# A change to a kernel

A Trainium2 kernel in raw Bass. Each change is traced through the code before it is run; then its result is given, and at the end why.

## The inputs

From the reference program:

~~~python
D_MODEL = 1024
BATCH = 1
SEQ = 512
DEPTH = 2
CHUNK = 64
MEM_LEN = 256
EPS = 1e-6
NEG_INF = -1e30
A_Q_HEADS = 8
A_KV_HEADS = 2
A_HEAD_DIM = 64
A_WINDOW = 128
A_WIN_CHUNKS = A_WINDOW // CHUNK
A_WIDTH = A_Q_HEADS * A_HEAD_DIM
B_HEADS = 4
B_KEY_DIM = 128
B_VAL_DIM = 128
B_WIDTH = B_HEADS * B_VAL_DIM
ROT_BASE = 10000.0
C_WIDTH = D_MODEL
C_CONV = 3
X_HEADS = 4
X_HEAD_DIM = D_MODEL // X_HEADS
EVEN_SPLITS = (A_WIDTH,
               A_KV_HEADS * A_HEAD_DIM,
               A_KV_HEADS * A_HEAD_DIM,
               A_WIDTH,
               B_HEADS * B_KEY_DIM,
               B_HEADS * B_KEY_DIM,
               B_WIDTH,
               B_WIDTH)
EVEN_IN = sum(EVEN_SPLITS)
EVEN_SPLIT_POINTS = tuple(int(p) for p in np.cumsum(EVEN_SPLITS)[:-1])
MIX_WIDTH = A_WIDTH + B_WIDTH
ODD_IN = 4 * C_WIDTH
N_EVEN = (DEPTH + 1) // 2
N_ODD = DEPTH // 2
DEPTH_2 = 1
POOL_WINDOWS = (2, 4, 8, 16)
POOL_GROUPS = 4
POOL_GROUP_DIM = D_MODEL // 8
MLA_HEADS = 8
def setup_inputs(seed=0):
    out = dict(first_inputs(seed))
    for name, value in second_inputs(seed + 1).items():
        if name != "x":
            out[name + "_2"] = value
    return out
def setup_inputs(seed=0):
    import zlib
    import numpy as np
    out = dict(_drawn_inputs(seed))
    spreads = {}
    factors = {'e_norm': 3.01,
     'e_sink': 64.0,
     'o_norm': 2.917,
     'o_conv_b': 3.846,
     'c_norm': 8.0,
     'c_mem_norm': 8.0,
     'gate_b_2': 6.28,
     'q_norm_g_2': 5.214,
     'kv_norm_g_2': 5.827,
     'mem_norm_g_2': 8.0,
     'b_router_group_2': 64.0,
     'b_router_expert_2': 31.384,
     'pool_scale_2': 8.0,
     'ffn_norm_g_2': 4.813}
    for name, (base, spread) in spreads.items():
        noise = np.random.default_rng([zlib.crc32(name.encode()), seed]).standard_normal(out[name].shape)
        drawn = base * np.exp(spread * noise) if base else spread * noise
        out[name] = __import__('jax').numpy.asarray(drawn.astype(out[name].dtype))
    for name, factor in factors.items():
        out[name] = (out[name] * factor).astype(out[name].dtype)
    return out
~~~

## The kernel

This version passes the check below. Parts that the changes do not touch are left out, as marked.

~~~python
from contextlib import ExitStack
import numpy as np
import concourse.bass as bass
from concourse import mybir
F32 = mybir.dt.float32
F32R = mybir.dt.float32r
I32 = mybir.dt.int32
ALU = mybir.AluOpType
ACT = mybir.ActivationFunctionType
AX = mybir.AxisListType
P = 128
T = 512
TT = T // P
D = 1024
KT = D // P
# ... lines 16 to 21 left out
BANKS = 4
# ... lines 23 to 26 left out
QUADS = EXPERTS // 4
# ... lines 28 to 55 left out
UNIT0, ACC0, RELEASE = {}, {}, []
_u = _a = _used = 0
for _name, _n, _accs, _ends in STREAM:
    UNIT0[_name], ACC0[_name] = _u, _a
# ... lines 60 to 88 left out
def build(nc, stream, x_in, mem_in, mem2_in, vectors, tables, decay, window, causal, pool_edge, positions, ident_in,
          router_w, router_b, iota_in, slot_in, before_in, w_gu, w_dn, out):
    ctx = ExitStack()
    with ctx:
# ... lines 93 to 96 left out
        X = sb("X", [P, KT, T])
        xa_hi = sb("xa_hi", [P, KT, T], F32R)
        xa_lo = sb("xa_lo", [P, KT, T], F32R)
# ... lines 100 to 102 left out
        arena = sb("arena", [P, 11264])
# ... lines 104 to 113 left out
        rck = sb("rck", [P, 4])
        nsink = sb("nsink", [P, KT])
        rcf = sb("rcf", [P, 4])
        rcq = sb("rcq", [P, 4])
# ... lines 118 to 136 left out
        ex_low = sb("ex_low", [P, KT * T])
        ex_raw = sb("ex_raw", [P, TT, D])
        def ps(name, shape):
            return ctx.enter_context(nc.psum_tensor(name, shape, F32))
        G = ps("G", [P, BANKS, T])
        S = ps("S", [P, 2, T])
        TR = ps("TR", [P, T])
        O = ps("O", [P, T])
        def V(name, j):
            return vec[:, VECTORS[name][0] + j:VECTORS[name][0] + j + 1]
# ... lines 147 to 154 left out
        lat_hi = cm_hi[:, :].rearrange("p (a b) -> p a b", a=5)
        lat_lo = cm_lo[:, :].rearrange("p (a b) -> p a b", a=5)
# ... lines 157 to 160 left out
        full = sem("acc_full")
        evac = sem("acc_evacuated")
# ... lines 163 to 166 left out
        col_full = sem("norm_cols")
        col_root = sem("norm_root")
        diag = sem("norm_diag")
        bc_full = sem("norm_bc")
# ... lines 171 to 183 left out
        dve_order = sem("dve_order")
# ... lines 185 to 244 left out
        NORMS = [("e", KT, T, KT), ("m0", KT, MEM, KT), ("c0", KT, T, KT), ("o", KT, T, KT), ("m1", KT, MEM, KT),
                 ("c1", KT, T, KT), ("fm", 2 * KT, T, KT), ("kvd", 2, T, 2), ("qd", 3, T, 3),
# ... lines 247 to 264 left out
        SU = {}
        n = 0
        for name, k in (("swa", 16), ("x0", 8), ("x1", 8), ("mla", 32), ("x2", 8)):
            SU[name] = n
# ... lines 269 to 271 left out
        for name, k in (("ag", 4), ("bg", 4), ("conv", 8), ("mla", 8), ("pool", 8), ("mem", 8)):
# ... lines 273 to 289 left out
        c_gl, c_gs, c_y32 = A(3072, 2, T), A(4096, 2, T), A(5120, 2, T)
        RBq, RBk = A(0, T), A(512, T)
        krope = A(1024, 2, T)
        cos2, sin2 = A(2048, T), A(2560, T)
        cosq, sinq = A(3072, T), A(3584, T)
        rope_pos, rope_cos, rope_sin, rope_ang, rope_turns = A(9216, T), A(9216, T), A(9728, T), A(10240, T), A(10752, T)
        maskc = A(4096, P)
        RBf = A(4224, T)
        sumsq_f, diag_f = U[:, 7, :], U[:, 6, :]
        qrope = A(4992, 2, T)
# ... lines 300 to 305 stand in the diff
        p_y32 = A(1664, 2, T)
        pooled = [A(1664, T), A(2176, T), A(7168, T), A(10624, T)]
        m2raw, q2 = A(2816, KT, MEM), A(3072, 4, T)
        k2t, v2t = A(5120, 4, MEM), A(6144, 2, T)
        P2, PT2 = A(0, 2, T), A(1024, 4, T)
        rw = A(0, KT, 36)
        r_b, r_iota = A(288, 36), A(324, 32)
        r_lg = A(356, 4, 36)
        r_t = [A(512 + 128 * i, 4, 32) for i in range(8)]
        r_s = [A(1536 + 4 * i, 4) for i in range(16)]
        r_iota64 = A(1600, 32)
        gu_w = [[A(4096, KT, 512), ex_low[:, :].rearrange("p (k n) -> p k n", k=KT)],
# ... lines 318 to 323 left out
        before = A(10624, P)
# ... lines 325 to 327 left out
        tok_hi = xa_hi[:, :, :].rearrange("p (t a) c -> p t (a c)", t=TT)
        tok_lo = xa_lo[:, :, :].rearrange("p (t a) c -> p t (a c)", t=TT)
        sel = yb_hi[:, 0:4, :].rearrange("p a b -> p (a b)")[:, 0:TT * 2 * P].rearrange("p (t s) -> p t s", t=TT)
        wsel = U[:, 6:8, :].rearrange("p a b -> p (a b)").rearrange("p (t s) -> p t s", t=TT)
        sel_t = [yb_hi[:, 4 + i, :] for i in range(2)]
        ys_hi = mem_hi.rearrange("p a b -> p (a b)").rearrange("p (a b) -> p a b", b=T)
        ys_lo = mem_lo.rearrange("p a b -> p (a b)").rearrange("p (a b) -> p a b", b=T)
        xg = U[:, 0:4, :].rearrange("p a (b c) -> p (a b) c", c=2 * P)
        hid = [U[:, 4, i * FFN:(i + 1) * FFN] for i in range(2)]
        hid_t = [U[:, 5, i * 2 * P:(i + 1) * 2 * P] for i in range(2)]
        silu_g = [RB[:, 0:2 * P], RB[:, 2 * P:4 * P]]
        pair_bank = (O, TR)
# ... lines 340 to 346 stand in the diff
        def ret_o(h):
            return O[:, :] if h % 2 == 0 else TR[:, :]
        def ret_sums(h):
            return G[:, 2 if h < 3 else 1, :]
        def x_o(j):
# ... lines 352 to 357 stand in the diff
            sp.dma_start(vec[:, :], vectors).then_inc(vec_land, 16)
            sp.dma_start(w_ring[:, 0, :], stream[0]).then_inc(landed[0], 16)
            for f in range(KT):
                sp.dma_start(X[:, f, :], x_in[:, f, :]).then_inc(x_land[f], 16)
            sp.dma_start(ident[:, :], ident_in).then_inc(boot, 16)
            sp.dma_start(cosT, tables[0]).then_inc(boot, 16)
            sp.dma_start(sinT, tables[1]).then_inc(boot, 16)
            sp.dma_start(RBm[:, :], window).then_inc(boot, 16)
            for n in range(1, RING):
                sp.dma_start(w_ring[:, n, :], stream[IN_DRAM[n]]).then_inc(landed[n], 16)
# ... lines 368 to 380 left out
            sp.wait_ge(full, ACC0["w_out"] + KT)
# ... lines 382 to 413 left out
        def _(pool):
            nc.gpsimd.memset(ones[:, :], 1.0).then_inc(consts, 1)
            nc.gpsimd.memset(eps[:, :], EPS).then_inc(consts, 1)
            def lows(first, last):
                with pool.Fori(first // RING, last // RING) as r:
# ... lines 419 to 424 left out
        def _(act):
            act.wait_ge(consts, 2)
            state = {"high": 0}
            def highs_through(n):
                while state["high"] <= min(n, LOADED_PADDED - 1):
                    m = state["high"]
                    act.wait_ge(landed[m % RING], 16 * (m // RING + 1))
                    if m >= RING:
                        kind, value = RELEASE[m - RING]
                        act.wait_ge(full if kind == "full" else used, value)
                    nc.scalar.activation(hi_ring[:, m % RING, :], w_ring[:, m % RING, :], ACT.Copy).then_inc(high, 1)
                    state["high"] += 1
            def unit_done(name, i):
                highs_through(UNIT0[name] + i + RING)
# ... lines 439 to 448 left out
            def norm_root(name, width):
                i, _, _, n, w, _ = NB[name]
                act.wait_ge(col_full, i + 1)
                nc.scalar.activation(root[:, 0:w // P], O[:, 0:w // P], ACT.Sqrt, bias=eps[:, :],
                                     scale=1.0 / width).then_inc(col_root, 1)
# ... lines 454 to 474 left out
            def gate(acc, g, logits, result, func, bias=0.0):
                act.wait_ge(evac, acc + 1)
# ... lines 477 to 527 left out
            def mem_norm(name, raw, landed_sem, gain, beside):
                for f in range(KT):
                    norm_tile(name, f, raw[:, f, :], V(gain, f), mem_hi[:, f, :], (landed_sem, 16))
# ... lines 531 to 535 left out
            def residual(stage, norm, gain, split=True):
                for f in range(KT):
                    unit_done(stage, f)
                    norm_tile(norm, f, X[:, f, :], V(gain, f) if gain else None, xa_hi[:, f, :],
                              (evac, ACC0[stage] + f + 1))
            mem_norm("m0", Umem, mem_land[0], "m_norm0", "e_out")
            residual("e_out", "c0", "c_norm0")
            def cross(i, norm):
                for name, k in ((f"k{i}", 8), (f"v{i}a", 4), (f"v{i}b", 4), (f"q{i}", 8)):
                    for j in range(k):
                        unit_done(name, j)
                        if name[0] == "k" and j == 2:
                            norm_root(norm, D)
                base = SU[f"x{i}"]
# ... lines 550 to 553 left out
                for u in range(8):
                    hp, t = divmod(u, TT)
# ... lines 556 to 562 left out
            OB = {"x0": 8, "x1": 16, "mla": 24, "x2": 32}
# ... lines 564 to 567 left out
            norm_root("o", D)
            for f in range(KT):
                for i in range(4):
                    unit_done("conv", 4 * f + i)
# ... lines 572 to 577 left out
            for i, (dst, arg) in enumerate(((cos2, rope_cos), (sin2, rope_sin))):
# ... lines 579 to 581 left out
            for f in range(KT):
                unit_done("o1", f)
                act.wait_ge(evac, ACC0["o1"] + f + 1)
                nc.scalar.activation(xa_hi[:, f, :], X[:, f, :], ACT.Identity,
# ... lines 586 to 589 left out
                nc.scalar.activation(sq[:, 0, :], X[:, f, :], ACT.Square).then_inc(xsq, 1)
                act.wait_ge(ssq, tile0 + 2 * f)
                nc.scalar.activation(sq[:, 1, :], X[:, f, :], ACT.Square, scale=V("final1", f)).then_inc(xsq, 1)
            unit_done("kvd", 0)
            act.wait_ge(col_full, i + 1)
            nc.scalar.activation(root[:, :], O[:, 0:4], ACT.Sqrt, bias=eps[:, :], scale=1.0 / D).then_inc(fm_root, 1)
            act.wait_ge(fm_mid, 1)
            nc.scalar.activation(root[:, :], fm_ss[:, :], ACT.Sqrt, bias=eps[:, :], scale=1.0 / D).then_inc(col_root, 1)
            unit_done("kvd", 1)
            for j in range(2):
                norm_tile("kvd", j, U[:, 3 + j, :], V("kv_norm", j), lat_hi[:, 3 + j, :],
                          (evac, ACC0["kvd"] + j + 1))
            unit_done("kr", 0)
            norm_root("kvd", 256)
            for j in range(3):
# ... lines 605 to 631 stand in the diff
                    norm_root("m2", D)
                unit_done("br_mla", 2 * f)
                gate(ACC0["br_mla"] + 2 * f, GB["mla"] + f, b_gl, b_gs, ACT.Sigmoid, V("gate_b1", f))
                if 2 <= f < 6:
                    for g in (2 * f - 4, 2 * f - 3):
                        norm_tile("m2", g, m2raw[:, g, :], V("m2_norm", g), mem_hi[:, g, :], (mem_land[2], 16))
                unit_done("br_mla", 2 * f + 1)
            for g in range(4):
                high_of((y_ready, YB["pooled"] + g + 1), pooled[g], yb_hi[:, g, :])
            for g in range(4):
                unit_done("k2", g)
            for j in range(4):
                unit_done("v2", j)
            unit_done("pool_w", 0)
            for g in range(4):
                high_of((evac, ACC0["pool_w"] + g + 1), p_y32[:, g % 2, :], yb_hi[:, 4 + g, :])
            def merged_high(f):
                high_of((y_ready, YB["merged"] + f + 1), U[:, f, :], xa_hi[:, f, :])
            def branch(stage, g0, bias, last=False):
                for f in range(0, KT, 2):
                    for e in range(2):
                        unit_done(stage, f // 2 * 3 + e)
                        gate(ACC0[stage] + 2 * f + e, g0 + f + e, b_gl, b_gs, ACT.Sigmoid, V(bias, f + e))
                    if last and f == KT - 2:
                        act.wait_ge(full, ACC0[stage] + 2 * f + 2)
                        for h in range(f):
                            merged_high(h)
                    unit_done(stage, f // 2 * 3 + 2)
            branch("g_pool", GB["pool"], "gate_b0")
            for j in range(4):
                unit_done("xq", j)
            base = SU["x2"]
# ... lines 664 to 667 left out
            for u in range(8):
                hp, t = divmod(u, TT)
# ... lines 670 to 672 left out
                if u == 6:
                    unit_done("g_mem", 0)
                if t == TT - 1:
                    for e in range(2):
                        j = 2 * hp + e
                        high_of((o_full, OB["x2"] + j + 1), x2_o(j), yb_hi[:, j, :])
# ... lines 679 to 686 left out
            def raw_rows(f):
                act.wait_ge(tr_full, f + 1)
                src = (O[:, :], TR[:, :])[f % 2].rearrange("p (t n) -> p t n", t=TT)
                nc.scalar.activation(ex_raw[:, :, f * P:(f + 1) * P], src, ACT.Copy).then_inc(raw_up, 1)
            for f in range(KT):
                unit_done("w_out", f)
                norm_tile("ffn", f, X[:, f, :], None, None, (evac, ACC0["w_out"] + f + 1))
                if f:
                    raw_rows(f - 1)
            norm_root("ffn", D)
# ... lines 697 to 699 left out
            for t in range(TT):
                nc.scalar.activation(tok_hi[:, t, :], ex_raw[:, t, :], ACT.Copy, scale=rc[:, t:t + 1]).then_inc(tm_hi, 1)
# ... lines 702 to 732 left out
            def round_of(rd):
                first = rd * QUADS
# ... lines 735 to 738 left out
            def squares(again, added):
                base = NB["f2"][1] + again * KT
                for f in range(KT):
# ... lines 742 to 748 left out
                    nc.scalar.activation(sq[:, f % 2, :], X[:, f, :], ACT.Square).then_inc(xsq, 1)
# ... lines 750 to 758 left out
            for f in range(KT):
                nc.scalar.activation(U[:, f, :], X[:, f, :], ACT.Identity, scale=V("final2", f)).then_inc(gained, 1)
        @block.vector
        def _(dve):
# ... lines 763 to 765 left out
            def note(ins):
                ins.then_inc(dve_order, 1)
                state["n"] += 1
            def settle():
                dve.wait_ge(dve_order, state["n"])
            def do(ins):
                note(ins)
                settle()
# ... lines 774 to 787 left out
            def norm_cols(name, dst):
                i, _, _, n, w, _ = NB[name]
                dve.wait_ge(col_root, i + 1)
                do(nc.vector.reciprocal(dst[:, 0:w // P], root[:, 0:w // P]))
                for t in range(w // P):
                    ins = nc.vector.tensor_scalar(sq[:, 0, t * P:(t + 1) * P], ident[:, :], dst[:, t:t + 1], None,
                                                  ALU.mult)
                    if t < w // P - 1:
                        note(ins)
                ins.then_inc(diag, 1)
            def norm_bc(name, dst):
                i, w = BC[name], NB[name][4]
                dve.wait_ge(bc_full, i + 1)
                nc.vector.tensor_copy(dst[:, 0:w], TR[:, 0:w]).then_inc(rb_ready, 1)
                dve.wait_ge(rb_ready, i + 1)
# ... lines 803 to 805 left out
            def take(a):
                dve.wait_ge(full, a + 1)
            def scaled(a, dst, by, w=T, done=1):
                take(a)
                nc.vector.tensor_tensor(dst, G[:, a % BANKS, 0:w], by, ALU.mult).then_inc(evac, done)
            def by_token(a, dst, col):
                take(a)
                nc.vector.tensor_scalar(dst, G[:, a % BANKS, 0:T], col, None, ALU.mult).then_inc(evac, 1)
            def rotate_pair(a, heads, cos, sin):
# ... lines 815 to 818 left out
                nc.vector.tensor_tensor(rot4[:, 3, :], pB, cos, ALU.mult).then_inc(evac, 1)
                settle()
                dve.wait_ge(evac, a + 1)
# ... lines 822 to 827 left out
                ins.then_inc(evac, 1)
                settle()
                dve.wait_ge(evac, a + 2)
            def rotated(a, cos, sin):
                take(a)
                bank = G[:, a % BANKS, :]
# ... lines 834 to 839 left out
                ins.then_inc(evac, 1)
                settle()
                dve.wait_ge(evac, a + 1)
            def maxima(u, heads, width, scale, mask=None, mask_at=0):
# ... lines 844 to 847 left out
                else:
# ... lines 849 to 852 left out
                    part = score(u, mask_at, width)
# ... lines 854 to 857 left out
            def negative_maxima(u, width, scale, mask, sink):
                dve.wait_ge(s_full, u + 1)
                for h in range(2):
                    part = score(u, h * width, (h + 1) * width)
# ... lines 862 to 866 left out
            def normalise(u, heads, width, probs, sink=False):
                dve.wait_ge(s_exp, u + 1)
                if sink:
                    do(nc.vector.tensor_tensor(den[:, at(u), 0:heads], den[:, at(u), 0:heads],
                                               esnk[:, at(u), 0:heads], ALU.add))
                do(nc.vector.reciprocal(rcp[:, at(u), 0:heads], den[:, at(u), 0:heads]))
                for h in range(heads):
                    part = prob(probs, u, h * width, (h + 1) * width)
                    ins = nc.vector.tensor_scalar(part, part, rcp[:, at(u), h:h + 1], None, ALU.mult)
                    if h < heads - 1:
                        note(ins)
                ins.then_inc(s_norm, 1)
# ... lines 879 to 900 left out
            nc.vector.tensor_tensor(ak[64:P, 1, :], G[64:P, a % BANKS, :], RB[64:P, :], ALU.mult).then_inc(evac, 1)
# ... lines 902 to 922 left out
            def swa_y(j):
# ... lines 924 to 926 left out
                nc.vector.tensor_tensor(e_y32[:, j % 2, :], O[:, :], e_gs[:, g % 2, :], ALU.mult).then_inc(y_ready, 1)
# ... lines 928 to 984 left out
            def residual(stage, norm, gain, beside=None, also=None):
                tiles = 0
                for f in range(KT):
# ... lines 988 to 991 left out
                    nc.vector.tensor_tensor(X[:, f, :], X[:, f, :], G[:, a % BANKS, :], ALU.add).then_inc(evac, 1)
# ... lines 993 to 1052 left out
            for f in range(KT):
# ... lines 1054 to 1057 left out
                dve.wait_ge(evac, a + 3)
# ... lines 1059 to 1061 left out
                do(nc.vector.scalar_tensor_tensor(c_cv, c_z[:, 0:T], V("conv_w0", f), c_cv, ALU.mult, ALU.add))
                do(nc.vector.tensor_tensor(c_cv, c_cv, c_gb, ALU.mult))
                g = GB["conv"] + f
                scaled(a + 3, c_gl[:, g % 2, :], RB[:, :])
# ... lines 1066 to 1070 left out
            residual("o_out", "c1", "c_norm1", beside="m1")
# ... lines 1072 to 1075 left out
            do(nc.vector.tensor_scalar(sin2, sin2, V("sign2", 0), None, ALU.mult))
            i, tile0, split0 = NB["fm"][0:3]
            for f in range(KT):
                take(ACC0["o1"] + f)
                nc.vector.tensor_tensor(X[:, f, :], X[:, f, :], G[:, (ACC0["o1"] + f) % BANKS, :],
                                        ALU.add).then_inc(evac, 1)
                dve.wait_ge(xhi, split0 + f + 1)
                nc.vector.scalar_tensor_tensor(xa_lo[:, f, :], X[:, f, :], fm_gain[:, f:f + 1], xa_hi[:, f, :],
# ... lines 1084 to 1095 left out
            do(nc.vector.tensor_tensor(fm_ss[:, :], O[:, 4:8], rcf[:, :], ALU.mult))
# ... lines 1097 to 1100 left out
            for t in range(TT):
                note(nc.vector.tensor_scalar(sq[:, 0, t * P:(t + 1) * P], ident[:, :], rc[:, t:t + 1], None, ALU.mult))
            for t in range(TT):
                ins = nc.vector.tensor_scalar(diag_f[:, t * P:(t + 1) * P], ident[:, :], rcf[:, t:t + 1], None,
                                              ALU.mult)
                if t < TT - 1:
                    note(ins)
            ins.then_inc(diag, 1)
            dve.wait_ge(bc_full, i + 1)
            note(nc.vector.tensor_copy(RB[:, :], TR[:, :]))
            nc.vector.tensor_copy(RBf, O[:, :]).then_inc(rb_ready, 1)
            settle()
            dve.wait_ge(rb_ready, i + 1)
            for j in range(2):
                scaled(ACC0["kvd"] + j, U[:, 3 + j, :], RB[:, :])
                norm_tile("kvd", j, U[:, 3 + j, :], V("kv_norm", j), lat_hi[:, 3 + j, :], lat_lo[:, 3 + j, :])
            note(nc.vector.tensor_tensor(cosq, cos2, RB[:, :], ALU.mult))
            do(nc.vector.tensor_tensor(sinq, sin2, RB[:, :], ALU.mult))
            a = ACC0["kr"]
            rotated(a, cosq, sinq)
            for e in range(2):
                r = slice(64 * e, 64 * e + 64)
                note(nc.vector.tensor_tensor(krope[r, e, :], sq[r, 0, :], sq[r, 1, :], ALU.subtract))
            settle()
            norm_cols("kvd", rck)
            scaled(ACC0["qd"], U[:, 0, :], RB[:, :])
            norm_bc("kvd", RBk)
            for j in range(3):
                if j:
# ... lines 1130 to 1152 stand in the diff
                    do(nc.vector.tensor_tensor(qrope[:, e, :], sq[:, 0, :], sq[:, 1, :], ALU.subtract))
                    scaled(a + 3 * e + 1, qn[:, 2 * e, :], RBq)
                    scaled(a + 3 * e + 2, qn[:, 2 * e + 1, :], RBq, done=1 if e == 0 else 3 + half)
                def top(u):
                    t = u % TT
                    maxima(base + u, 1, P * (t + 1), 192 ** -0.5, maskc, P * t)
                def mla_low(j):
# ... lines 1160 to 1172 stand in the diff
                take(a)
                if g == 0:
                    for z in (pu, pa, pb_):
                        note(nc.vector.memset(z[:, 0:16], 0.0))
                    settle()
                scaled(a, pu[:, 16:16 + T], RB[:, :])
                dve.wait_ge(evac, a + 1)
                src = pu
                for lag in range(g + 1):
                    dst = pa if src is not pa else pb_
# ... lines 1183 to 1191 left out
            for f in range(KT):
                g = GB["mla"] + f
                a = ACC0["br_mla"] + 2 * f
                scaled(a, b_gl[:, g % 2, :], RB[:, :])
                if f == KT - 1:
                    norm_cols("m2", rcm)
                dve.wait_ge(gate_done, g + 1)
                take(a + 1)
                nc.vector.tensor_tensor(U[:, f, :], G[:, (a + 1) % BANKS, :], b_gs[:, g % 2, :],
                                        ALU.mult).then_inc(evac, 1)
                if 2 <= f < 6:
                    dve.wait_ge(mem_land[2], 16)
                    for g in (2 * f - 4, 2 * f - 3):
                        norm_tile("m2", g, m2raw[:, g, :], V("m2_norm", g), mem_hi[:, g, :], mem_lo[:, g, :])
            norm_bc("m2", RBm)
            for g in range(4):
                low_of(pooled[g], yb_hi[:, g, :], yb_lo[:, g, :], y_low)
            for j in range(4):
                scaled(ACC0["k2"] + j, k2t[:, j, :], RBm[:, :], MEM)
            for m in range(MT):
                by_token(ACC0["v2"] + m, v2t[:, m, :], rcm[:, m:m + 1])
            for g in range(4):
                a = ACC0["pool_w"] + g
                take(a)
                nc.vector.tensor_scalar(p_y32[:, g % 2, :], G[:, a % BANKS, :], V("pool_scale", g), None,
                                        ALU.mult).then_inc(evac, 1)
                low_of(p_y32[:, g % 2, :], yb_hi[:, 4 + g, :], yb_lo[:, 4 + g, :], y_low)
            def branch(stage, g0, last=False):
                for f in range(0, KT, 2):
                    a = ACC0[stage] + 2 * f
                    for e in range(2):
                        scaled(a + e, b_gl[:, (g0 + f + e) % 2, :], RB[:, :])
                    if last and f == KT - 2:
                        for h in range(f):
                            low_of(U[:, h, :], xa_hi[:, h, :], xa_lo[:, h, :], y_low)
                    for e in range(2):
                        dve.wait_ge(gate_done, g0 + f + e + 1)
                        take(a + 2 + e)
                        nc.vector.tensor_tensor(b_tmp, G[:, (a + 2 + e) % BANKS, :], b_gs[:, (g0 + f + e) % 2, :],
                                                ALU.mult).then_inc(evac, 1)
                        dve.wait_ge(evac, a + 3 + e)
# ... lines 1233 to 1258 left out
            for f in range(KT):
                a = ACC0["w_out"] + f
                take(a)
                nc.vector.tensor_tensor(X[:, f, :], X[:, f, :], G[:, a % BANKS, :], ALU.add).then_inc(evac, 1)
                dve.wait_ge(evac, a + 1)
                nc.vector.tensor_scalar(U[:, f, :], X[:, f, :], V("ffn", f), None, ALU.mult).then_inc(rt_in, 1)
# ... lines 1265 to 1353 left out
            def add(it, first, last):
                for f in range(first, last):
                    dve.wait_ge(sc_full, it * KT + (f + 1))
                    dve.wait_ge(x_add, it * KT + (f + 1))
                    nc.vector.tensor_tensor(X[:, f, :], X[:, f, :], S[:, f % 2, :], ALU.add).then_inc(x_add, 1)
# ... lines 1359 to 1367 left out
            def quad(it, r, before=True, more=True, squares=False):
# ... lines 1369 to 1380 left out
                for p in range(2):
                    dve.wait_ge(st_full, it * 2 + (p + 1))
                    nc.vector.tensor_scalar(sel_t[p], G[:, 2 + p, :], 0.0, None, ALU.is_gt).then_inc(st_ready, 1)
                    nc.vector.tensor_reduce(wslot[:, p:p + 1], G[:, 2 + p, :], AX.X, ALU.add).then_inc(ws_ready, 1)
# ... lines 1385 to 1402 left out
            def round_of(rd):
                first = rd * QUADS
# ... lines 1405 to 1431 left out
        def _(pe):
            pe.wait_ge(consts, 2)
            def mm(*args, **kw):
                return nc.tensor.matmul(*args, **kw)
            def three(out_ap, n, cols, hi, lo, first, last, weights_move=False):
                wh, wl = hi_ring[:, n % RING, cols], lo_ring[:, n % RING, cols]
                for i, (w, x) in enumerate(((wh, hi), (wh, lo), (wl, hi))):
                    a, b = (x, w) if weights_move else (w, x)
                    ins = mm(out_ap, a, b, start=first and i == 0, stop=last and i == 2)
                return ins
            def bank_free(a):
                if a >= BANKS:
                    pe.wait_ge(evac, a - BANKS + 1)
            def unit_ready(n):
                pe.wait_ge(low, n + 1)
            def tile(name, i, hi, lo, w=T, acc=None, k0=0, k=KT, part=0, ready=None):
                n = UNIT0[name] + i
                a = ACC0[name] + i if acc is None else acc
                unit_ready(n)
                bank_free(a)
                for kk in range(k):
                    if ready:
                        pe.wait_ge(*ready(kk))
                    b = part * k + kk
                    ins = three(G[:, a % BANKS, 0:w], n, slice(b * P, (b + 1) * P), hi[:, k0 + kk, 0:w],
                                lo[:, k0 + kk, 0:w], kk == 0, kk == k - 1)
                ins.then_inc(full, 1)
            def first_two(name, hi, lo, ready, cut, bank_ready=None):
                for ks in (range(cut), range(cut, KT)):
                    for i in range(2):
# ... lines 1462 to 1467 left out
                        for kk in ks:
                            pe.wait_ge(*ready(kk))
                            ins = three(G[:, a % BANKS, :], n, slice(kk * P, (kk + 1) * P), hi[:, kk, :],
                                        lo[:, kk, :], kk == 0, kk == KT - 1)
                        if ks[-1] == KT - 1:
                            ins.then_inc(full, 1)
            def piece(name, i, hi, lo, ks):
                n, a = UNIT0[name] + i, ACC0[name] + i
                if ks[0] == 0:
                    unit_ready(n)
                    bank_free(a)
                for kk in ks:
                    ins = three(G[:, a % BANKS, :], n, slice(kk * P, (kk + 1) * P), hi[:, kk, :], lo[:, kk, :],
                                kk == 0, kk == KT - 1)
                if ks[-1] == KT - 1:
                    ins.then_inc(full, 1)
            def wide(name, units, tiles, hi, lo, k0=0, k=KT, beside=None):
                a = ACC0[name]
                for t in range(tiles):
                    bank_free(a + t)
                per = k // units
                for i in range(units):
                    n = UNIT0[name] + i
                    unit_ready(n)
                    for t in range(tiles):
                        for q in range(per):
                            kk = i * per + q
                            ins = three(G[:, (a + t) % BANKS, :], n, slice(q * T, (q + 1) * T),
                                        hi[:, k0 + kk, t * P:(t + 1) * P], lo[:, k0 + kk, t * P:(t + 1) * P],
                                        kk == 0, kk == k - 1, True)
                        if i == units - 1:
                            ins.then_inc(full, 1)
                    if i < units - 1:
                        ins.then_inc(used, 1)
                    if beside and i == 0:
                        beside()
            def norm_cols(name):
                i, base, _, n, w, _ = NB[name]
                pe.wait_ge(ssq, base + n)
                for t in range(w // P):
                    ins = mm(O[:, t:t + 1], sumsq[:, t * P:(t + 1) * P], ones[:, 0:1], start=True, stop=True)
                ins.then_inc(col_full, 1)
            def norm_bc(name):
                i, w = BC[name], NB[name][4]
                pe.wait_ge(diag, i + 1)
                mm(TR[:, 0:w], ones[:, :], sq[:, 0, 0:w], start=True, stop=True).then_inc(bc_full, 1)
# ... lines 1514 to 1527 left out
            def scores_free(u):
                if u >= 4:
                    pe.wait_ge(s_exp, u - 2 if u < SU["x0"] and at(u) == 2 else u - 3)
# ... lines 1531 to 1543 left out
            def values_by_token():
                pe.wait_ge(evac, ACC0["e_av"] + 1)
# ... lines 1546 to 1549 left out
            def swa_scores(u):
                j, t = divmod(u, TT)
                scores_free(u)
                k0 = max(0, t - 1) * P
# ... lines 1554 to 1573 left out
            for u in range(4):
                pe.wait_ge(evac, ACC0["e_bv"] + u + 1)
                swa_scores(u)
            tile("e_ag", 0, xa_hi, xa_lo)
# ... lines 1578 to 1592 left out
            def ret_sum(h):
                pe.wait_ge(evac, ACC0["e_bg"] + (1 if h < 3 else 4))
# ... lines 1595 to 1597 left out
                mm(ret_sums(h), ones[:, :], sq[:, 0, :], start=True, stop=True).then_inc(rsum, 1)
# ... lines 1599 to 1620 left out
            def project(stage, hi, lo, base, sems, cut, beside=None):
                first_two(stage, hi, lo, lambda kk: (sems, base + kk + 1), cut,
# ... lines 1623 to 1632 left out
            def cross(i, norm_name):
                for j in range(KT):
# ... lines 1635 to 1637 left out
                    if j == 4:
                        norm_bc(norm_name)
                wide(f"v{i}a", 4, MT, mem_hi, mem_lo)
                wide(f"v{i}b", 4, MT, mem_hi, mem_lo)
                for j in range(KT):
                    tile(f"q{i}", j, xa_hi, xa_lo)
                base = SU[f"x{i}"]
                ob = {0: 8, 1: 16}[i]
                def scores(u):
                    hp, t = divmod(u, TT)
                    if u in (0, 2, 3, 4):
                        pe.wait_ge(evac, ACC0[f"q{i}"] + {0: 4, 2: 5, 3: 6, 4: 8}[u])
                    scores_free(base + u)
                    for h in range(2):
                        for d in range(2):
                            j = 2 * (2 * hp + h) + d
                            ins = mm(score(base + u, h * MEM, (h + 1) * MEM), U[:, j, t * P:(t + 1) * P],
                                     xk[:, j, :], start=d == 0, stop=d == 1)
                    ins.then_inc(s_full, 1)
                def values(j):
                    hp, h = divmod(j // 2, 2)
# ... lines 1659 to 1662 left out
                    for m in range(MT):
                        ins = mm(x_o(j), xv[:, m, j * P:(j + 1) * P], xPT[hp][:, 2 * h + m, :],
# ... lines 1665 to 1678 left out
            tile("conv", 0, xa_hi, xa_lo, ready=low_ready("o"))
            norm_cols("o")
            tile("conv", 1, xa_hi, xa_lo)
            norm_bc("o")
            for i in range(2, 32):
                tile("conv", i, xa_hi, xa_lo)
            project("o_out", yb_hi, yb_lo, YL["conv"], y_low, KT - 1, beside="m1")
            cross(1, "c1")
            project("o1", yb_hi, yb_lo, 8, o_free, KT - 2)
            tile("kvd", 0, xa_hi, xa_lo, ready=low_ready("fm"))
            i, tile0 = NB["fm"][0], NB["fm"][1]
            pe.wait_ge(ssq, tile0 + 2 * KT)
            for e, total in enumerate((sumsq[:, :], sumsq_f)):
                for t in range(TT):
                    ins = mm(O[:, 4 * e + t:4 * e + t + 1], total[:, t * P:(t + 1) * P], ones[:, 0:1],
                             start=True, stop=True)
            ins.then_inc(col_full, 1)
            tile("kvd", 1, xa_hi, xa_lo)
            pe.wait_ge(diag, i + 1)
            mm(TR[:, :], ones[:, :], sq[:, 0, :], start=True, stop=True)
            mm(O[:, :], ones[:, :], diag_f, start=True, stop=True).then_inc(bc_full, 1)
            tile("kr", 0, xa_hi, xa_lo)
            pe.wait_ge(rb_ready, i + 1)
            norm_cols("kvd")
            tile("qd", 0, xa_hi, xa_lo)
            norm_bc("kvd")
            for j in range(1, 3):
# ... lines 1706 to 1721 stand in the diff
                        n, c = UNIT0[f"uq{half}"] + b // BLOCKS, b % BLOCKS
                        unit_ready(n)
                        ins = three(G[:, a % BANKS, :], n, slice(c * P, (c + 1) * P), lat_hi[:, kk, :],
                                    lat_lo[:, kk, :], kk == 0, kk == 2)
# ... lines 1726 to 1732 stand in the diff
                    q, w = slice(t * P, (t + 1) * P), P * (t + 1)
# ... lines 1734 to 1757 stand in the diff
                tile("br_mla", 2 * f + 1, yb_hi, yb_lo,
                     ready=(lambda kk: (o_free, 16 + kk + 1)) if f == 0 else None)
                if f == KT - 2:
                    norm_cols("m2")
            norm_bc("m2")
            for j in range(4):
                tile("k2", j, mem_hi, mem_lo, MEM)
            wide("v2", 4, MT, mem_hi, mem_lo)
            for g in range(4):
                tile("pool_w", 0, yb_hi, yb_lo, acc=ACC0["pool_w"] + g, k0=g, k=1, part=g,
                     ready=lambda kk: (y_low, YL["pooled"] + g + 1))
            def branch(stage, k0, ready, begun=0):
                for f in range(0, KT, 2):
                    a = ACC0[stage] + 2 * f
                    for e in range(2):
                        if f + e >= begun:
                            tile(stage, f // 2 * 3 + e, xa_hi, xa_lo, acc=a + e)
                    for e in range(2):
                        tile(stage, f // 2 * 3 + 2, yb_hi, yb_lo, acc=a + 2 + e, k0=k0, k=4, part=e, ready=ready)
            branch("g_pool", 4, lambda kk: (y_low, YL["y_pool"] + kk + 1))
            for j in range(4):
                tile("xq", j, xa_hi, xa_lo)
            pe.wait_ge(rb_ready, NB["m2"][0] + 1)
            base = SU["x2"]
            def scores2(u):
                hp, t = divmod(u, TT)
                if u in (0, 2, 3):
                    pe.wait_ge(evac, ACC0["xq"] + (2, 2, 3, 4)[u])
                scores_free(base + u)
                for h in range(2):
                    j = 2 * hp + h
                    ins = mm(score(base + u, h * MEM, (h + 1) * MEM), q2[:, j, t * P:(t + 1) * P],
# ... lines 1790 to 1793 left out
            for u in range(8):
# ... lines 1795 to 1797 left out
                hp, t = divmod(u, TT)
# ... lines 1799 to 1802 left out
                piece("g_mem", e, xa_hi, xa_lo, ks)
                if t == TT - 1:
                    pe.wait_ge(pt_ready, base + u + 1)
                    for h in range(2):
# ... lines 1807 to 1809 left out
                        for m in range(MT):
                            ins = mm(x2_o(j), v2t[:, m, j * P:(j + 1) * P], PT2[:, 2 * h + m, :],
                                     start=m == 0, stop=m == MT - 1)
                        ins.then_inc(o_full, 1)
            branch("g_mem", 0, lambda kk: (o_free, 24 + kk + 1), begun=2)
            def router(kk):
                pe.wait_ge(rt_in, kk + 1)
                for t in range(TT):
                    ins = mm(S[:, 0, t * 36:(t + 1) * 36], U[:, kk, t * P:(t + 1) * P], rw[:, kk, :],
                             start=kk == 0 and t == 0, stop=kk == KT - 1 and t == TT - 1)
                if kk == KT - 1:
# ... lines 1821 to 1845 left out
            mm(S[:, 1, P:2 * P], ones[:, :], assigned, start=True, stop=True).then_inc(rk_full, 1)
# ... lines 1847 to 1870 left out
            def scatter(it, first, last):
                for p in range(2):
                    pe.wait_ge(ys_l, it * 4 + (2 * p + first // 4 + 1))
# ... lines 1874 to 1933 left out
            def round_of(rd):
                first = rd * QUADS
# ... lines 1936 to 1958 left out
def lay_out_stream(i):
# ... lines 1960 to 1983 left out
    pool, qd, kvd, kr, xq, g0, g1, g2 = split(i["w_in_2"][0], (512, 384, 256, 64, 512, D, D, D))
    out += units(qd) + units(kvd)
    out += units(np.tile(kr, (1, 2))) + units(np.tile(np.roll(kr, 32, axis=1), (1, 2)))
    uq = i["w_uq_2"][0].reshape(384, 8, 192)
    for half in range(2):
        out += units(i["w_uv_2"][0][:, half * T:(half + 1) * T], T)
        uk = i["w_uk_2"][0][:, half * T:(half + 1) * T]
# ... lines 1991 to 2053 left out
def kernel(**inputs):
# ... lines 2055 to 2079 left out
    args = [nc.dram_tensor(f"in_{k}_dram", v.shape, mybir.dt.from_np(v.dtype), kind="ExternalInput").ap() for k, v in arrays.items()]
# ... lines 2081 to 2089 left out
~~~

## The check

Each version is built for the chip and then run in the instruction-level simulator with its race detector on. The run must end, and the outputs must be finite and agree with the reference within bounds. A version can fail by a data race, a semaphore race, a deadlock, NaN or inf, wrong values, a read of memory that it has not written, or a refusal by the build. The simulator fills memory that was never written with NaN and refuses most reads of bytes that still belong to an earlier tile.

## Change 1, to the kernel above

~~~diff
--- before.py
+++ after.py
@@ -300,6 +300,8 @@
         vh = A(6016, 4, T)
         mP, mPT = A(8064, 2, T), A(9088, 4, T)
         qn, kn = U[:, 0:4, :], U[:, 4:8, :]
+        vh1 = ex_raw[:, 2:4, :].rearrange("p a b -> p (a b)").rearrange("p (h c) -> p h c", h=4)
+        kn1 = ex_low[:, 4 * T:KT * T].rearrange("p (h c) -> p h c", h=4)
         b_gl, b_gs, b_tmp = A(8064, 2, T), A(9088, 2, T), A(10112, T)
         pu, pa, pb_ = A(0, T + 16), A(528, T + 16), A(1056, T + 16)
         edge = A(1600, 4, 16)
@@ -340,7 +342,10 @@
         def at(u):
             return u % 4
         def score(u, lo, hi):
-            first = ACC0["e_ag"] + u // TT if u < SU["x0"] else 3 if u >= SU["x2"] else 0
+            if u < SU["x0"]:
+                first = ACC0["e_ag"] + u // TT
+            else:
+                first = 3 if u >= SU["x2"] else 1 if u >= SU["mla"] else 0
             return S[:, at(u), lo:hi] if at(u) < 2 else G[:, (first + at(u)) % BANKS, lo:hi]
         def prob(probs, u, lo, hi):
             return probs[:, at(u), lo:hi] if at(u) < 2 else sq[:, at(u) - 2, lo:hi]
@@ -352,6 +357,8 @@
             return (O[:, :], G[:, 0, :], G[:, 1, :], O[:, :], TR[:, :], G[:, 0, :], G[:, 1, :], O[:, :])[j]
         def x2_o(j):
             return (O[:, :], G[:, 0, :], TR[:, :], O[:, :])[j]
+        def beside_bank(n):
+            return 2 - n % 2
         block = ctx.enter_context(nc.Block())
         @block.sync
         def _(sp):
@@ -605,27 +612,32 @@
                 unit_done("qd", j)
                 norm_tile("qd", j, U[:, j, :], V("q_norm", j), lat_hi[:, j, :], (evac, ACC0["qd"] + j + 1))
             base = SU["mla"]
+            unit_done("uv0", 0)
+            norm_root("qd", 384)
+            unit_done("uk0", 0)
             for half in range(2):
-                for name, k in ((f"uv{half}", 1), (f"uk{half}", 1), (f"uq{half}", 3)):
-                    for j in range(k):
-                        unit_done(name, j)
-                        if name == "uv0":
-                            norm_root("qd", 384)
+                unit_done(f"uq{half}", 0)
                 def one(u):
                     exps(base + u, 1, P * (u % TT + 1), 192 ** -0.5, mP)
                 for u in range(3):
                     one(16 * half + u)
+                for j in range(1, 3):
+                    unit_done(f"uq{half}", j)
                 for u in range(16 * half, 16 * half + 16):
                     t = u % TT
                     copy_t(base + u, mPT[:, 0:t + 1, t * P:(t + 1) * P], P * (t + 1), True)
                     if u + 3 < 16 * half + 16:
                         one(u + 3)
+                    if u % 16 == 10:
+                        unit_done("pool" if half else "uv1", 0)
                     if t == TT - 1:
                         j = u // TT
                         high_of((o_full, OB["mla"] + j + 1), O[:, :], yb_hi[:, j, :])
+                if half == 0:
+                    unit_done("uk1", 0)
             act.dma_start(edge, pool_edge).then_inc(edge_land, 16)
             act.dma_start(m2raw, mem2_in).then_inc(mem_land[2], 16)
-            for g in range(4):
+            for g in range(1, 4):
                 unit_done("pool", g)
             for f in range(KT):
                 if f == KT - 1:
@@ -1130,23 +1142,26 @@
                     scaled(ACC0["qd"] + j, U[:, j, :], RB[:, :])
                 norm_tile("qd", j, U[:, j, :], V("q_norm", j), lat_hi[:, j, :], lat_lo[:, j, :])
             base = SU["mla"]
+            for t in range(TT):
+                by_token(ACC0["uv0"] + t, vh[:, t, :], rck[:, t:t + 1])
+            norm_cols("qd", rcq)
+            for j in range(4):
+                scaled(ACC0["uk0"] + j, kn[:, j, :], RBk)
+            norm_bc("qd", RBq)
+            note(nc.vector.tensor_tensor(cosq, cos2, RBq, ALU.mult))
+            do(nc.vector.tensor_tensor(sinq, sin2, RBq, ALU.mult))
+            def beside(n):
+                a = ACC0["uv1"] + n
+                take(a)
+                bank = G[:, beside_bank(n), :]
+                if n < TT:
+                    nc.vector.tensor_scalar(vh1[:, :, n * P:(n + 1) * P], bank.rearrange("p (h d) -> p h d", h=4),
+                                            rck[:, n:n + 1], None, ALU.mult).then_inc(evac, 1)
+                else:
+                    nc.vector.tensor_tensor(kn1[:, n - TT, :], bank, RBk, ALU.mult).then_inc(evac, 1)
             for half in range(2):
                 if half:
                     dve.wait_ge(o_full, 24 + 4)
-                for t in range(TT):
-                    by_token(ACC0[f"uv{half}"] + t, vh[:, t, :], rck[:, t:t + 1])
-                if half == 0:
-                    norm_cols("qd", rcq)
-                for j in range(4):
-                    scaled(ACC0[f"uk{half}"] + j, kn[:, j, :], RBk)
-                    if half:
-                        for f in range(2 * j, 2 * j + 2):
-                            note(nc.vector.scalar_tensor_tensor(X[:, f, :], X[:, f, :], V("final1", f), RBf,
-                                                                ALU.mult, ALU.mult))
-                if half == 0:
-                    norm_bc("qd", RBq)
-                    note(nc.vector.tensor_tensor(cosq, cos2, RBq, ALU.mult))
-                    do(nc.vector.tensor_tensor(sinq, sin2, RBq, ALU.mult))
                 a = ACC0[f"uq{half}"]
                 for e in range(2):
                     rotated(a + 3 * e, cosq, sinq)
@@ -1160,13 +1175,22 @@
                     low_of(O[:, :], yb_hi[:, j, :], yb_lo[:, j, :], o_free)
                 for u in range(3):
                     top(16 * half + u)
+                normalise(base + 16 * half, 1, P, mP)
                 for u in range(16 * half, 16 * half + 16):
-                    normalise(base + u, 1, P * (u % TT + 1), mP)
+                    if u + 1 < 16 * half + 16:
+                        normalise(base + u + 1, 1, P * ((u + 1) % TT + 1), mP)
                     if u + 3 < 16 * half + 16:
                         top(u + 3)
                     if u % TT == 1 and u > 16 * half + 1:
                         mla_low(u // TT - 1)
+                    if half == 0 and u % 2 == 1:
+                        beside(u // 2)
+                    if half and u % 16 in (0, 1, 3, 5, 7, 9, 11, 13):
+                        f = (u % 16 + 1) // 2
+                        note(nc.vector.scalar_tensor_tensor(X[:, f, :], X[:, f, :], V("final1", f), RBf,
+                                                            ALU.mult, ALU.mult))
                 mla_low(4 * half + 3)
+            settle()
             dve.wait_ge(edge_land, 16)
             for g in range(4):
                 a = ACC0["pool"] + g
@@ -1706,16 +1730,35 @@
                 tile("qd", j, xa_hi, xa_lo)
             base = SU["mla"]
             pe.wait_ge(rb_ready, NB["kvd"][0] + 1)
+            wide("uv0", 1, TT, lat_hi, lat_lo, 3, 2)
+            norm_cols("qd")
+            for j in range(4):
+                tile("uk0", 0, lat_hi, lat_lo, acc=ACC0["uk0"] + j, k0=3, k=2, part=j)
+            norm_bc("qd")
+            def beside(half, p):
+                if half:
+                    piece("pool", p // KT, xa_hi, xa_lo, [p % KT])
+                    return
+                t, kk = divmod(p, 2)
+                bank = G[:, beside_bank(t), :]
+                if kk == 0:
+                    pe.wait_ge(evac, ACC0["uv1"] + max(0, t - 1))
+                    unit_ready(UNIT0["uv1"] if t < TT else UNIT0["uk1"])
+                if t < TT:
+                    rows_of = slice(t * P, (t + 1) * P)
+                    ins = three(bank, UNIT0["uv1"], slice(kk * T, (kk + 1) * T), lat_hi[:, 3 + kk, rows_of],
+                                lat_lo[:, 3 + kk, rows_of], kk == 0, kk == 1, True)
+                else:
+                    b = 2 * (t - TT) + kk
+                    ins = three(bank, UNIT0["uk1"], slice(b * P, (b + 1) * P), lat_hi[:, 3 + kk, :],
+                                lat_lo[:, 3 + kk, :], kk == 0, kk == 1)
+                if kk == 1:
+                    ins.then_inc(full, 1)
             for half in range(2):
-                wide(f"uv{half}", 1, TT, lat_hi, lat_lo, 3, 2)
-                if half == 0:
-                    norm_cols("qd")
-                for j in range(4):
-                    tile(f"uk{half}", 0, lat_hi, lat_lo, acc=ACC0[f"uk{half}"] + j, k0=3, k=2, part=j)
-                if half == 0:
-                    norm_bc("qd")
                 for i, j in enumerate(UQ_ORDER):
                     a = ACC0[f"uq{half}"] + i
+                    if half and i == 1:
+                        pe.wait_ge(evac, a - 1)
                     bank_free(a)
                     for kk in range(3):
                         b = 3 * j + kk
@@ -1726,7 +1769,7 @@
                     ins.then_inc(full, 1 if i < 5 else 3 + half)
                 def queries_ready(u):
                     if u % 16 in (0, 2, 3, 8, 12):
-                        pe.wait_ge(evac, ACC0[f"uq{half}"] + {0: 2, 2: 3, 3: 4, 8: 5, 12: 6}[u % 16])
+                        pe.wait_ge(evac, ACC0[f"uq{half}"] + {0: 2, 2: 4, 3: 5, 8: 5, 12: 6}[u % 16])
                 def scores(u):
                     h, t = divmod(u, TT)
                     hh = h % 4
@@ -1734,24 +1777,29 @@
                     queries_ready(u)
                     scores_free(base + u)
                     s = score(base + u, 0, w)
-                    mm(s, qn[:, hh, q], kn[:, hh, 0:w], start=True, stop=False)
+                    keys = kn1 if half else kn
+                    mm(s, qn[:, hh, q], keys[:, hh, 0:w], start=True, stop=False)
                     mm(s, qrope[:, hh // 2, q], krope[:, hh % 2, 0:w], start=False, stop=True).then_inc(s_full, 1)
                 for u in range(4):
                     scores(16 * half + u)
+                for p in range(2):
+                    beside(half, p)
                 for u in range(16 * half, 16 * half + 16):
                     transposed(base + u, mP, u % TT + 1)
                     if u + 4 < 16 * half + 16:
                         scores(u + 4)
+                    if u % 16 < 14:
+                        beside(half, u % 16 + 2)
                     if u % TT == TT - 1:
                         h = u // TT
                         pe.wait_ge(pt_ready, base + u + 1)
                         if h:
                             pe.wait_ge(o_free, 16 + h)
                         for kt in range(TT):
-                            ins = mm(O[:, kt * P:T], vh[:, kt, (h % 4) * P:(h % 4 + 1) * P], mPT[:, kt, kt * P:T],
-                                     start=kt == 0, stop=kt == TT - 1)
+                            v = vh1[:, h % 4, kt * P:(kt + 1) * P] if half else vh[:, kt, h * P:(h + 1) * P]
+                            ins = mm(O[:, kt * P:T], v, mPT[:, kt, kt * P:T], start=kt == 0, stop=kt == TT - 1)
                         ins.then_inc(o_full, 1)
-            for g in range(4):
+            for g in range(2, 4):
                 tile("pool", g, xa_hi, xa_lo)
             for f in range(KT):
                 tile("br_mla", 2 * f, xa_hi, xa_lo)
~~~

### Trace

1. Hunks in order.
- Views: `vh1` is half of `ex_raw` (2048 columns as 4×512), and `kn1` is the upper half of `ex_low` (4×512).
- `score`: MLA units take `first = 1`.
- `beside_bank(n)`: G bank 2 or 1.
- ACT: `unit_done` calls move, and `pool` unit 0 is done inside half 1.
- DVE: uv0/uk0 work is hoisted; `beside(n)` writes `vh1`/`kn1`; `normalise` runs one unit ahead; X scaling is spread over half 1.
- PE: uv1/uk1 are interleaved in half 0 and pool 0 and 1 in half 1; waits change before uq1 and in `queries_ready`; keys and values of half 1 come from the new views; the last pool loop starts at 2.

2. Which banks do the accumulators hold? The STREAM text is left out. The old waits pair score unit 2 in G2 with evac a+3 and unit 3 in G3 with evac a+4, which fits ACC0["uq"] ≡ 0 mod 4. uq0 counts 5+3 = 8, uv1 and uk1 four each, so uq1 = uv1+8, also ≡ 0. uq1 counts 5+4 = 9, so pool ≡ 1: pool 0 in G1, pool 1 in G2, pool 2 in G3, pool 3 in G0.

3. Scores. `base` = 16+8+8 = 32, so at(base+u) = u%4. Slot 2 is G[(1+2)%4] = G3 and slot 3 is G0. uq accumulators a..a+5 occupy G0,1,2,3,0,1. Unit 2 needs a+3 drained and waits evac a+4. Unit 3 needs a+4 drained and waits a+5. Both new constants (`2: 4, 3: 5`) match. Units 64 and up still take `first = 3`. Head 2 (u=8) needs `qrope[1]` and qn[2], given by evac 5; head 3 gets 6 from the final increment.

4. Could `beside` on PE collide with uq0 leftovers? For t=0 the wait is evac uv1+0 = uq0+8, reached only by the last `scaled` with done=3. G1 and G2 are then empty. t=1 has the same wait. t=2 (p=4, trip 2) waits uv1+1, the drain of n=0 from the same G2. t=7 (p=14, trip 12) waits uv1+6, the drain of n=5 from G1. Scores use G3, G0 and S; values use O. The target of `transposed` is in left-out lines; `beside` would share a bank only if that target were G1 or G2.

5. Do these waits close a cycle? The DVE issues beside(0) at u=1, after normalise(2) and top(4); scores(4) are issued in PE trip 0. PE t=4 (trip 6) waits uv1+3, given at DVE u=5 after normalise(6), top(8) and mla_low(0). scores(8) come in PE trip 4, exp 6 in ACT trip 3, and head 0's values in PE trip 3. PE t=6 (trip 10) waits uv1+5, given at DVE u=9 after top(12) from PE trip 8 and mla_low(1) from trip 7. Trip 12 needs DVE u=11, whose top(14) uses scores from trip 10. Each dependence points backward, so none blocks.

6. Does `normalise` ahead break the slots? DVE trip u runs normalise(u+1), then top(u+3). exp u+1 was issued by ACT in trip u-2, or in the prologue. PE transposed(u) needs normalise(u), given in the previous DVE trip. scores(u+4) wait s_exp for exp u, issued already. one(u+3) reuses slot u-1 after copy_t(u-1) and copy_t(u). The prologue normalises 0 and trip 15 skips, so every unit is normalised once.

7. Start of half 1. uq1's i=0 writes G0; its previous user is score 15, whose exponent preceded s_norm, and that is what transposed(15) waits for (its wait is in left-out lines). i=1 writes G1: `pe.wait_ge(evac, a - 1)` is evac uq1 = uv1+8, all eight side tiles drained, including n=7 in G1 and n=6 in G2. i=2 and i=3 follow that wait; G3's last score is drained as G0's was. The DVE waits o_full 28 before overwriting qn and sq, after the last half-0 reads.

8. Layouts. DVE writes `vh1[:, :, n*P:(n+1)*P]` from a bank split as head × 128, so each head row holds token tile n's values. PE reads `vh1[:, h % 4, kt*P:(kt+1)*P]`, keys by dims: consistent. kn1[:, n-TT, :] is one head with b = 2*(t-TT)+kk, as tile's `part*k+kk`. uv1's `slice(kk*T, ...)` matches `wide` with per = 2. The vh and kn reads of half 0 have h in 0..3. The last of the eight writes is covered by evac uq1+2 at `queries_ready(16)`. Each DVE side operation has one PSUM input and an SBUF output, which the Trainium skill's PSUM page allows.

9. Pool in half 1. p=0 comes from before the loop and p=15 from trip 13: sixteen pieces, eight per tile. p=0 waits evac pool-3 = uq1+6, met only by the jump to uq1+9, so G1's a+5 is drained. p=8 waits uq1+7. G1 and G2 stay apart from scores. Interleaved groups lie in different banks, and a first-matmul flag clears only its own bank's bits. The full increments come after uq1's 4, so counts stay in line. The remaining tiles are 2 and 3, and DVE still takes four.

10. ACT's ring. unit_done("uv1") at u=10 needs full uv1+4, given at p=7 in trip 5. unit_done("pool",0) at u=10 likewise needs p=7. uk1's release comes at p=15 in trip 13, before ACT's end of half. uk1 lies two units after uq0's last, and pool 1 two after uq1's last, so both are converted if RING is at least 2; its value is left out. uq's units 1 and 2 are done after one(2), when their full counts already stand. The qd root follows uv0, and PE's column sums need nothing later.

11. X scaling. u = 0,1,3,...,13 give f = 0,1,...,7, each once. Could ACT's DMA into `m2raw` (A 2816..4864) overrun RBf (4224..4736)? ACT issues it after high_of waits o_full 32. That needs s_norm of unit 15, and normalise(15) at DVE u=14 contains `do(...reciprocal)`, which settles the u=13 X operation. The mask's last read, top(15) at u=12, is also earlier. `edge` over krope follows all scores. The new `settle()` covers what remains.

12. Who else owns `ex_raw` and `ex_low` during MLA? Printed writers are `raw_rows`, in the w_out loop, and the gu_w view. The SP line `sp.wait_ge(full, ACC0["w_out"] + KT)` stands before expert work, but whether an earlier left-out DMA preloads `ex_low` is not visible. The printed lines show no earlier user.

13. Weighing. Banks, counts, layouts and waits all agree. The riskiest new access is uq1's second tile in G1 after side tile 7, closed by `pe.wait_ge(evac, a - 1)`. What is left is the unseen ownership of `ex_low` and the transpose bank. The forecast is a pass.

Verdict before the run: it passes the check (chance of passing: 83 in 100).

### Result

The version passed the check. It also gave the right result on a Trainium2 chip.

## Why change 1 passed

A near version failed with a data race:

~~~text
RaceCondition: Single-core race (core 0)
WRITE(arena) without proper synchronization with prior op READ(arena) which is DVE instruction #976, but this WRITE is only synchronized with DVE instructions through #975. The current op is SDMA packets on HWDGE queue of Activation (qActDynamicHW) engines 0,1,2,3,4,5,6,7,8,9,10,11,12,13,14,15 (#6 on engine 0).
[cut]
~~~

From that version to this one:

~~~diff
--- before.py
+++ after.py
@@ -1186,6 +1186,6 @@
                     if half == 0 and u % 2 == 1:
                         beside(u // 2)
-                    if half and u % 2 == 1:
-                        f = u % 16 // 2
+                    if half and u % 16 in (0, 1, 3, 5, 7, 9, 11, 13):
+                        f = (u % 16 + 1) // 2
                         note(nc.vector.scalar_tensor_tensor(X[:, f, :], X[:, f, :], V("final1", f), RBf,
                                                             ALU.mult, ALU.mult))
~~~

The easiest break is an ordering between the ACT DMA into `m2raw` and the DVE reads of `RBf`. `m2raw = A(2816, KT, MEM)` covers columns 2816 to 4864, and `RBf = A(4224, T)` covers 4224 to 4736. ACT issues the DMA after `high_of` waits o_full 24+7+1 = 32. That wait passes through PE's last transpose, which likely needs `s_norm` of unit 15 of half 1 (its wait is left out). DVE gives it at trip 14, where `normalise` first runs `do(nc.vector.reciprocal(...))`, and its `settle()` covers every counted operation before it.

The passing lines run the scaling at 0, 1, 3, ..., 13, so the last `RBf` read falls in trip 13 and is settled at trip 14. The near version used `if half and u % 2 == 1`, so its last read fell in trip 15, after the last `s_norm`. Its message says the write is ordered only through DVE #975 while #976 reads the arena. Likely #975 is that last `s_norm` instruction and #976 the trip-15 scaling. The later `settle()` holds only DVE, so it cannot order ACT's DMA.

The rule, a write must be ordered after every earlier read, comes from the message. Before the change the scaling stood in the `uk1` loop, ahead of all of half 1's scores.

The trace in hindsight. The forecast was right. Step 11 decided it: it recounts f = 0 to 7, finds the overlap with `m2raw`, and closes it with the reciprocal in `normalise(15)` at trip 14, the exact ordering the near version lacked. Step 13 ranks uq1's tile in G1 as the riskiest access; the near run shows a thinner margin at step 11.

Step 4 left the bank of `transposed` open, step 10 the value of RING, and step 12 the earlier use of `ex_low`. Step 2 inferred the bank residues and step 7 relied on an unseen wait. The pass shows that none of these fails in the simulator, and the chip gave the right result.

To carry over. When reads are spread through a pipelined loop whose `normalise` runs one unit ahead, check that the last read precedes the final increment that releases another queue's DMA over the same bytes; a settle after the loop holds only its own engine.
